# A change to a kernel

A Trainium2 kernel in raw Bass. Each change is traced through the code before it is run; then its result is given, and at the end why.

## The inputs

From the reference program:

~~~python
D_MODEL = 1024
BATCH = 1
SEQ = 128
DEPTH = 1
DEC_BATCH = 1
DEC_SEQ = 512
PAST_LEN = 128
GRID_W = 64
ROPE_BASE = 10000.0
RET_HEADS = 4
RET_DK = 128
RET_DV = 256
RET_CHUNK = 128
DIFF_HEADS = 8
DIFF_DH = 64
Q_BLOCK = 128
FFN_HIDDEN = -(-8 * D_MODEL // (3 * 256)) * 256
RET_QK_W = RET_HEADS * RET_DK
RET_V_W = RET_HEADS * RET_DV
DIFF_QK_W = DIFF_HEADS * 2 * DIFF_DH
DIFF_V_W = DIFF_HEADS * 2 * DIFF_DH
W_IN_COLS = 2 * RET_QK_W + 2 * RET_V_W + 2 * DIFF_QK_W + DIFF_V_W + 2 * D_MODEL
RMS_EPS = 1e-6
GN_EPS = 1e-5
kernel_name = "hybrid_retention_diffattn_dit_step"
~~~

The reference program's inputs, by name, type and shape:

~~~text
x_prompt: float32 [1, 128, 1024]
x_sample: float32 [1, 512, 1024]
state_ret_fwd: float32 [1, 1, 4, 128, 256]
state_ret_bwd: float32 [1, 1, 4, 128, 256]
cache_diff_k: float32 [1, 1, 128, 8, 2, 64]
cache_diff_v: float32 [1, 1, 128, 8, 128]
c: float32 [1, 1024]
c_ctx: float32 [1024]
norm1_g: float32 [1, 1024]
norm2_g: float32 [1, 1024]
w_ada: float32 [1, 1024, 6144]
b_ada: float32 [1, 6144]
w_in: float32 [1, 1024, 8192]
b_gate: float32 [1, 2048]
ret_decay_fwd: float32 [1, 4]
ret_decay_bwd: float32 [1, 4]
ret_gn_g: float32 [1, 1024]
w_ret_out: float32 [1, 1024, 1024]
diff_lambda_q1: float32 [1, 64]
diff_lambda_k1: float32 [1, 64]
diff_lambda_q2: float32 [1, 64]
diff_lambda_k2: float32 [1, 64]
diff_subln_g: float32 [1, 128]
w_diff_out: float32 [1, 1024, 1024]
w_o: float32 [1, 1024, 1024]
w_ffn_gate: float32 [1, 1024, 2816]
w_ffn_up: float32 [1, 1024, 2816]
w_ffn_down: float32 [1, 2816, 1024]
final_norm_g: float32 [1024]
~~~

## The kernel

This version passes the check below. Parts that the changes do not touch are left out, as marked.

~~~python
from contextlib import ExitStack
import numpy as np
import concourse.bass as bass
from concourse import mybir
F32 = mybir.dt.float32
F32R = mybir.dt.float32r
ACT = mybir.ActivationFunctionType
ALU = mybir.AluOpType
AX = mybir.AxisListType
P = 128
D = 1024
KT = D // P
LAT_TILES = 4
TILES = 5
LAT = LAT_TILES * P
TOK = TILES * P
HALF = TOK // 2
UC = 256
BANK = 512
RH = 4
# ... lines 21 to 38 left out
WC = 2 * UC
# ... lines 40 to 42 left out
def lay_out_phases():
    first, count, reader, before, start = {}, {}, {}, {}, {}
    unit, total = 0, {"act": 2, "dve": 2}
    last = [("act", 2), ("dve", 2)]
    for name, n, *readers in PHASES:
        first[name], count[name], reader[name] = unit, n, readers
        before[name] = list(last)
# ... lines 50 to 59 left out
            total[e] += 2 * n if same else n
        unit += n
    return first, count, reader, before, start
# ... lines 63 to 68 stand in the diff
GROUPS = 2
PER_GROUP = DH // GROUPS
QT = GROUPS + DH * LAT_TILES
DVE_KEYS = P
# ... lines 73 to 78 left out
def unit_of(name, i, par):
    return i * 2 + (FIRST[name] + par)
# ... lines 81 to 88 left out
def build(nc, a, o):
    with ExitStack() as ctx:
        arena_bytes = 205 * KB + 512
        ctx.enter_context(nc.sbuf_tensor("arena", [P, arena_bytes // 4], F32))
# ... lines 93 to 95 left out
        def small(name, shape, dt=F32):
            return ctx.enter_context(nc.sbuf_tensor(name, shape, dt))
        def sem(name):
            return ctx.enter_context(nc.semaphore(name))
        H, W, A, B, Y, M, S = 0, 40, 88, 128, 148, 168, 188
        h_hi = at("h_hi", H, [P, KT, TOK], F32R)
        h_lo = at("h_lo", H + 20, [P, KT, TOK], F32R)
        x_T = at("x_T", H + 20, [P, KT, TOK])
# ... lines 104 to 109 left out
        h2_hi = at("h2_hi", H, [P, KT, TOK], F32R)
        h2_lo = at("h2_lo", H + 20, [P, KT, TOK], F32R)
        w_raw = [at(f"w_raw{s}", W + 8 * s, [P, KT, UC]) for s in range(2)]
        w_hi = [at(f"w_hi{s}", W + 16 + 8 * s, [P, KT, UC], F32R) for s in range(2)]
        w_lo = [at(f"w_lo{s}", W + 32 + 8 * s, [P, KT, UC], F32R) for s in range(2)]
# ... lines 115 to 124 left out
        qk_r = at("qk_r", A, [P, 2 * RH, TOK])
# ... lines 126 to 142 left out
        gate_d = at("gate_d", Y, [P, KT, TOK])
        x1 = at("x1", Y, [P, TILES, D])
# ... lines 145 to 148 left out
        mixT = at("mixT", M, [P, KT, TOK])
        diag_r = at("diag_r", M, [P, TILES, P])
# ... lines 151 to 159 left out
        hf = at("hf", S + 10, [P, 3, TOK])
# ... lines 161 to 173 left out
        mod = small("mod", [P, 48, 2])
        silu_c = small("silu_c", [P, KT, 2])
        sc = small("sc", [P, KT, 2])
        stats = small("stats", [P, 40])
        rstd = small("rstd", [P, 40])
# ... lines 179 to 189 left out
        psum = ctx.enter_context(nc.psum_tensor("psum", [P, 8 * BANK], F32))
        def bank(b, n=BANK, at_=0):
            return psum[:, b * BANK + at_:b * BANK + at_ + n]
        def scores_at(n, m):
            first = 3 * (n % 2) * BANK + m * (896 if is_long(n) else 2 * BANK)
# ... lines 195 to 204 left out
        w_hi_done, w_lo_done = sem("w_hi_done"), sem("w_lo_done")
        mm_done = sem("mm_done")
        freed = {"act": sem("freed_act"), "dve": sem("freed_dve")}
# ... lines 208 to 210 left out
        ld_x1, ld_fin = sem("ld_x1"), sem("ld_fin")
# ... lines 212 to 227 left out
        norm = {n: {q: sem(f"{n}_{q}") for q in ("sums", "mean", "root", "scaled")}
                for n in ("norm1", "normy", "normo", "norm2", "normf")}
        n2t = {n: {q: sem(f"{n}_{q}") for q in ("ps", "f", "f2", "hi", "lo", "scale")} for n in ("h", "yg", "od", "h2")}
# ... lines 231 to 244 left out
        gate_sent, gate_row_in = sem("gate_sent"), sem("gate_row_in")
        mix_sum, mix_h, mix_l = sem("mix_sum"), sem("mix_h"), sem("mix_l")
        x1_done = sem("x1_done")
# ... lines 248 to 254 stand in the diff
            act.activation(w_hi[s][:, :, :], w_raw[s][:, :, :], ACT.Copy).then_inc(w_hi_done, 1)
        def dve_split(dve, unit, s):
            dve.wait_ge(w_hi_done, unit + 1)
            dve.tensor_tensor(w_lo[s][:, :, :], w_raw[s][:, :, :], w_hi[s][:, :, :].bitcast(F32),
                              ALU.subtract).then_inc(w_lo_done, 1)
        def pe_wait_unit(pe, name, i, par):
            r, val = BEFORE[name][par]
            pe.wait_ge(freed[r], val)
            per_pair = 4 if READER[name][0] == READER[name][1] else 2
            pe.wait_ge(freed[READER[name][par]], freed_after(name, i, par, 1) - per_pair)
            pe.wait_ge(w_lo_done, unit_of(name, i, par) + 1)
# ... lines 266 to 275 left out
        def T_products(pe, par, j, k, hi, lo):
            cs = slice(j * P, (j + 1) * P)
# ... lines 278 to 282 left out
        def pe_T_unit(pe, name, i, par, hi, lo, split=None):
            for j in range(2):
                for k in range(KT):
                    if split and par == 0 and j == 0:
                        pe.wait_ge(split[0], split[1] + k + 1)
                    last = T_products(pe, par, j, k, hi, lo)
                if name in ADA_FIRST and j == 1:
                    last = pe_ada_sums(pe, name, i, par)
                last.then_inc(mm_done, 1)
        def wide(w, k):
            return w[:, 2 * k:2 * k + 2, :].rearrange("p a b -> p (a b)")
        def pe_wide(pe, name, hi, lo, kt=KT, split=None):
            r, half = READER[name][0], kt // 2
# ... lines 296 to 303 left out
            def products(i, par, t, kk):
                k, ts = par * half + kk, slice(t * P, (t + 1) * P)
                for n, (w, x) in enumerate(((w_lo[par], hi), (w_hi[par], lo), (w_hi[par], hi))):
                    last = pe.matmul(bank(WIDE_BANKS[i][t]), x[:, k, ts], wide(w, kk),
                                     start=(k == 0 and n == 0), stop=(k == kt - 1 and n == 2))
                return last
# ... lines 310 to 349 left out
        def pe_dense(pe, name, unit, hi, lo, first=0, **kw):
            with pe.Fori(first, COUNT[name] // 2) as i:
                for par in range(2):
                    pe_wait_unit(pe, name, i, par)
                    unit(pe, name, i, par, hi, lo, **kw)
        def tiles_T(pe, which, src, k, pair):
# ... lines 356 to 391 stand in the diff
                if j == 1 and not own:
                    pe.wait_ge(q["lo"], KT - 1)
                for k in range(KT):
                    if j == 0 and own:
                        pe.wait_ge(q["lo"], k + 1)
                    last = T_products(pe, 0, j, k, hi, lo)
                    if j == 0 and k + 3 < KT:
                        if not own:
                            pe.wait_ge(q["lo"], k + 1)
                        block(k + 3)
                if name in ADA_FIRST and j == 1:
                    last = pe_ada_sums(pe, name, 0, 0)
                last.then_inc(mm_done, 1)
            pe_wait_unit(pe, name, 0, 1)
# ... lines 406 to 411 stand in the diff
        def first_pair_of_banks(k):
# ... lines 413 to 451 stand in the diff
                act.wait_ge(q["ps"], k + 1)
                act.activation(hi[:, k, :], in_pair(k), ACT.Copy, scale=scale(k)).then_inc(q["hi"], 1)
        def dve_to_T(dve, which, hi, lo, scale):
            for k in range(KT):
                split_T(dve, which, hi, lo, scale, k)
        def split_T(dve, which, hi, lo, scale, k):
# ... lines 458 to 475 left out
        block = ctx.enter_context(nc.Block())
        @block.sync
        def _(sp):
            w_in = a["w_in"][0].rearrange("(k p) c -> p k c", p=P)
            ada = a["w_ada"][0].rearrange("(k p) c -> p k c", p=P)
            for t in range(TILES):
                src = a["x_prompt"][0] if t == LAT_TILES else a["x_sample"][0, t * P:(t + 1) * P, :]
# ... lines 483 to 531 left out
            stream_wide("w_o", by_tile["w_o"], 0)
# ... lines 533 to 648 left out
        def _(pe):
# ... lines 650 to 760 left out
            with pe.Fori(0, RH - 1) as h:
                states_and_outputs(h, True)
            states_and_outputs(RH - 1, False)
            pe.wait_ge(r_y, AHEAD + RH * TILES)
# ... lines 765 to 771 stand in the diff
            pe_dense(pe, "q_d", pe_T_unit, h_hi, h_lo)
            pe_dense(pe, "k_d", pe_T_unit, h_hi, h_lo)
            pe_wide(pe, "v_d", h_hi, h_lo)
            pe.wait_ge(freed["act"], START["diff_out"]["act"])
# ... lines 776 to 841 left out
            pe.wait_ge(gate_cols_set, 2)
            pe.transpose(psum[0:4 * KT, 6 * BANK:6 * BANK + P], gate_cols[:, :, :, :].rearrange("p g c m -> p (g c m)"),
                         ident[:, :]).then_inc(gate_T_ps, 1)
# ... lines 845 to 855 stand in the diff
                pe_wide(pe, f"down{third}", hid_hi, hid_lo, kt=kt, split=(hid_l, tiles + AHEAD))
                tiles += kt
        @block.scalar
        def _(act):
# ... lines 860 to 863 left out
                return act.activation(prime[:, n:n + 1], ident[:, 0:1], func, **kw)
            act.wait_ge(rows_T, 1)
# ... lines 866 to 884 stand in the diff
                act.wait_ge(fin_part, TILES + min(t + 1, LAT_TILES))
                if t < LAT_TILES:
                    act.activation(y_out[:, t, :], y_out[:, t, :], ACT.Copy, scale=rstd[:, t:t + 1]).then_inc(y_done, 1)
                else:
                    act.activation(y_out[:, t, 0:WC], y_out[:, t, 0:WC], ACT.Copy, scale=rstd[:, t:t + 1]).then_inc(y_last_a, 1)
            def final_sums(i):
                for t in range(TILES):
                    block_sum("normf", 30, i, t)
                    if i == 1:
                        act.wait_ge(norm["normf"]["mean"], 1)
                        act.wait_ge(norm["normf"]["sums"], TILES + t + 1 + AHEAD)
                        act.activation(rstd[:, t:t + 1], stats[:, 2 * t + 1:2 * t + 2], ACT.Sqrt, scale=1.0 / D,
                                       bias=stats[:, 20 + t:21 + t]).then_inc(norm["normf"]["root"], 1)
                        if t:
# ... lines 899 to 907 stand in the diff
                    act.wait_ge(norm["norm1"]["sums"], n)
                act.activation(junk[:, :], x_nat[:, t, :], ACT.Square, accum_out=stats[:, t:t + 1]).then_inc(norm["norm1"]["sums"], 1)
            set_table(ACT.Sqrt)
            root("norm1", TILES)
            act.wait_ge(norm["norm1"]["scaled"], 1)
# ... lines 913 to 922 left out
            act.activation(w_hi[0][:, :, :], w_raw[0][:, :, :], ACT.Copy).then_inc(w_hi_done, 1)
            evacuate_row(1)
            def modulate_pair(p):
                q = n2t["h"]
                act.wait_ge(q["scale"], p + 1)
# ... lines 928 to 934 stand in the diff
                    act.activation(h_hi[:, k, :], hf[:, k % 3, :], ACT.Copy).then_inc(q["hi"], 1)
            modulate_pair(0)
            act_split(act, 1, 1)
            evacuate_row(2)
            act.wait_ge(kc_ps, 1)
            act.activation(kc_T[:, :, :].rearrange("p a b -> p (a b)"), psum[:, 4 * BANK:6 * BANK], ACT.Copy).then_inc(kc_done, 1)
# ... lines 941 to 946 left out
            def setup():
                act.wait_ge(setup_v, 1)
                act.activation(w_k[:, :, :], gam_c[:, :, :], ACT.Exp, scale=-1.0).then_inc(setup_a, 1)
                act.wait_ge(setup_v, 2)
                act.activation(stats[:, 8:16], gam_c[:, :, :].rearrange("p a b -> p (a b)"), ACT.Ln).then_inc(setup_a, 1)
                act.wait_ge(setup_v, 4)
                act.activation(lamv[:, 0:2], lamv[:, 0:2], ACT.Exp).then_inc(setup_a, 1)
                act.activation(gam_c[:, :, :], lg[:, :, :], ACT.Exp, scale=float(P)).then_inc(setup_a, 1)
                act.wait_ge(setup_v, 6)
                act.activation(w_k[:, :, :], w_k[:, :, :], ACT.Exp).then_inc(setup_a, 1)
                act.activation(decay[:, :, :], decay[:, :, :], ACT.Exp).then_inc(setup_a, 1)
                for n in range(2):
                    for h in range(RH):
                        act.activation(w_q[:, n, h, :], row_pos[:, n, :], ACT.Exp, scale=lg[:, n, h:h + 1]).then_inc(setup_a, 1)
            def first_dense(evacuate):
                act_split(act, 2, 0)
                evacuate(0, 0)
                evacuate(0, 1)
                for par in range(2):
                    act_split(act, unit_of("qk_r", 1, par) + 1, 1 - par)
                    if par == 0:
                        setup()
# ... lines 969 to 974 stand in the diff
            def dense_wide(name, evacuate, peel=False):
                groups = COUNT[name] // 2
                for i in range(groups):
                    if peel and i == groups - 1:
                        set_table(ACT.Sqrt)
                    act_split(act, unit_of(name, i, 0) + 1, 1)
# ... lines 981 to 991 left out
            def copy_T(name, dst, tile0, scale):
                def evacuate(i, par):
                    for j in range(2):
                        act.wait_ge(mm_done, ready(name, i, par, j))
                        act.activation(one_tile(dst, i * 4 + (tile0 + 2 * par + j)), T_tile(4 * par + 2 * j), ACT.Copy,
                                       scale=scale).then_inc(freed["act"], 1)
                return evacuate
            def copy_N(name, dst, func, after=0):
                def evacuate(i):
                    if after:
                        act.wait_ge(rope_done, after + AHEAD)
                    for t in range(TILES):
                        wait_tile(act, name, i, t)
                        if name in ADA_FIRST and t == LAT_TILES:
                            copy_ada(name, i, 1, bank(ada_wide_bank(i, 1), 4)).then_inc(ada_copied, 1)
                        act.activation(dst[:, t, i * WC:(i + 1) * WC], bank(WIDE_BANKS[i][t]), func).then_inc(freed["act"], 1)
# ... lines 1008 to 1014 left out
            def weigh_keys(h):
                act.wait_ge(r_kT, h + 1)
                for n in range(2):
                    act.activation(k_fb[:, n, :, :].rearrange("p a b -> p (a b)"), psum[:, 0:TOK], ACT.Copy,
                                   scale=w_k[:, n, bass.ds(h, 1)]).then_inc(r_kfb, 1)
            def store_and_evacuate(h, next_too):
# ... lines 1021 to 1031 left out
                for p_, c in enumerate(OUT_ORDER):
                    act.wait_ge(r_out, h * TILES + (p_ + 1))
                    act.activation(y_nat[:, c, bass.ds(h * RDV, RDV)], bank(6 + p_ % 2, RDV), ACT.Copy).then_inc(r_y, 1)
                act.wait_ge(r_ctx_out, h * 32 + 32)
            set_table(ACT.Copy).then_inc(r_y, AHEAD)
            act.wait_ge(setup_v, SETUP_DVE)
            copy_keys(0)
            weigh_keys(0)
# ... lines 1040 to 1047 stand in the diff
                    act.activation(y, y, ACT.Identity, scale=rstd[:, bass.ds(n, 1)],
                                   bias=rstd[:, bass.ds(n + RH * TILES, 1)]).then_inc(y_norm, 1)
            def gate(name, dst, col0):
                def evacuate(i, par):
                    if name == "gate_r":
                        normalize_head(i * 2 + par)
                    for j in range(2):
                        act.wait_ge(mm_done, ready(name, i, par, j))
                        if j == 1:
                            copy_ada(name, i, par)
                        tile = i * 4 + (2 * par + j)
                        act.activation(one_tile(dst, tile), T_tile(4 * par + 2 * j), ACT.Sigmoid,
# ... lines 1060 to 1066 stand in the diff
            dense("q_d", copy_T("q_d", qk_d, 0, DHD ** -0.5))
            dense("k_d", copy_T("k_d", qk_d, DH, 1.0))
            dense_wide("v_d", copy_N("v_d", v_d, ACT.Copy, after=12))
            act.wait_ge(r_ctx_out, RH * 32)
            act.wait_ge(k_ps, 1)
            act.activation(k_out[:, :], psum[:, 6 * BANK:8 * BANK], ACT.Copy).then_inc(k_copied, 1)
            def exp(n):
# ... lines 1074 to 1076 left out
                for m in range(2):
# ... lines 1078 to 1081 left out
                    for j in range(PER_GROUP):
                        at_, col = m * PER_GROUP + j, slice(j * P, (j + 1) * P)
# ... lines 1084 to 1086 left out
            def evacuate_T(n):
                size = keys_of(n)
# ... lines 1089 to 1091 left out
                if size == TOK:
                    act.activation(aT[:, n % 3, LAT_TILES, :], last_keys_T(n), ACT.Copy)
                    size = LAT
# ... lines 1095 to 1108 left out
            def mix_hi_part(i, par):
                for j in range(2):
                    act.wait_ge(mix_sum, i * 4 + (2 * par + j + 1))
                    tile = i * 4 + (2 * par + j)
                    act.activation(one_tile(mix_hi, tile), one_tile(mixT, tile), ACT.Copy).then_inc(mix_h, 1)
            dense("diff_out", mix_hi_part)
# ... lines 1115 to 1122 stand in the diff
                    for j in range(2):
                        if par == 0:
                            act.wait_ge(freed["dve"], i * 2 + START[name]["dve"])
                            act.wait_ge(mm_done, ready(name, i, 0, j))
                            act.activation(in_halves(silu_g[:, j, :]), T_tile(2 * j), ACT.Silu).then_inc(freed["act"], 1)
                        else:
                            act.wait_ge(freed["dve"], freed_after(name, i, 1, j))
                            tile = i * 2 + j
                            act.activation(hid_hi[:, bass.ds(tile, 1), :].rearrange("p a b -> p (a b)"),
                                           hid_f[:, j, :], ACT.Copy).then_inc(hid_h, 1)
# ... lines 1133 to 1139 stand in the diff
        @block.vector
        def _(dve):
            steps = [0]
            def link(ins):
                steps[0] += 1
                ins.then_inc(dve_step, 1)
                dve.wait_ge(dve_step, steps[0])
# ... lines 1147 to 1156 left out
            def norm2_mean(t0, t1):
                dve.wait_ge(norm["norm2"]["sums"], TILES + t1 + AHEAD)
                link(dve.reduce_sum(stats[:, 20 + t0:20 + t1], stats[:, 2 * t0:2 * t1].rearrange("p (t u) -> p t u", u=2), axis=AX.X))
                dve.tensor_scalar(rstd[:, t0:t1], stats[:, 20 + t0:20 + t1], 1.0 / D, RMS_EPS, ALU.mult, ALU.add).then_inc(norm["norm2"]["mean"], 1)
            def norm2_diagonal(t):
                dve.tensor_scalar(diag_r[:, t, :], ident[:, :], rstd[:, t:t + 1], None, ALU.mult).then_inc(norm["norm2"]["scaled"], 1)
            def mean(which, n, scale, eps, first=0):
                dve.tensor_scalar(rstd[:, 0:n], stats[:, first:first + n], scale, eps, ALU.mult, ALU.add).then_inc(norm[which]["mean"], 1)
# ... lines 1165 to 1181 left out
            def modulate_pair(p):
                q, two = n2t["h"], slice(2 * p, 2 * p + 2)
                dve.wait_ge(ada_cols, p + 1)
                for n, m in enumerate((SHIFT1, SCALE1)):
                    add = dve.tensor_tensor(mod[:, m + 2 * p:m + 2 * p + 2, :], shift_or_scale(p, n).rearrange("p (m s) -> p m s", s=2),
# ... lines 1187 to 1191 left out
                if p == 0:
                    dve.wait_ge(freed["dve"], 2)
                dve.scalar_tensor_tensor(sc[:, two, :], mod[:, SCALE1 + 2 * p:SCALE1 + 2 * p + 2, :], 1.0,
                                         cols[:, ROW_G1 + 2 * p:ROW_G1 + 2 * p + 2].unsqueeze(2).to_broadcast([P, 2, 2]),
                                         ALU.add, ALU.mult).then_inc(q["scale"], 1)
                dve.wait_ge(q["scale"], p + 1)
# ... lines 1198 to 1204 stand in the diff
                    dve.tensor_tensor(h_lo[:, k, :], hf[:, k % 3, :], h_hi[:, k, :].bitcast(F32), ALU.subtract).then_inc(q["lo"], 1)
            def first_ada_partial(slot, buf, use):
                dve.wait_ge(ada_a_in[buf], 16 * use)
# ... lines 1208 to 1223 left out
            def setup():
# ... lines 1225 to 1258 left out
            def ada_partial(name, i, par, ks=range(KT)):
                u = ADA_FIRST[name] + par
                for k in ks:
                    half = 2 * k // KT
                    if k % (KT // 2) == 0:
                        dve.wait_ge(ada_b_in[half], i * 32 + 16 * (u + 1))
                    ada_terms(k, par, ada_b[half][:, k % (KT // 2), :], ada_step, i * 32 + (16 + 16 * u))
            def dense(name, evacuate):
                with dve.Fori(0, COUNT[name] // 2) as i:
                    for par in range(2):
                        dve_split(dve, unit_of(name, i, par) + 1, 1 - par)
# ... lines 1270 to 1275 stand in the diff
                    for par in range(2):
                        if not (name == "down2" and i == groups - 1 and par == 1):
                            dve_split(dve, unit_of(name, i, par) + 1, 1 - par)
                        if name == "v_d" and not (i == groups - 1 and par == 1):
# ... lines 1280 to 1290 stand in the diff
                    dve.tensor_tensor(x, rope_tmp[:, :, :], swapped[:, :, :], ALU.add).then_inc(rope_done, 1)
                return evacuate
            nothing = lambda i: None
# ... lines 1294 to 1306 stand in the diff
                dve.wait_ge(r_s0, h * 32 + 32)
                for s in range(3):
                    dve.wait_ge(r_kv, h * 4 + (s + 1))
                    if s:
                        dve.wait_ge(r_state, h * 3 + s)
                    for n, (c_to, c_from) in enumerate(((s + 1, s), (2 - s, 3 - s))):
# ... lines 1313 to 1329 left out
            dve.tensor_scalar(rstd[:, 0:n], mean_var[:, :, 1], GN_EPS, None, ALU.add).then_inc(norm["normy"]["mean"], 1)
            inverse("normy", n)
            dve.scalar_tensor_tensor(rstd[:, n:2 * n], mean_var[:, :, 0], -1.0, rstd[:, 0:n], ALU.mult, ALU.mult).then_inc(norm["normy"]["scaled"], 1)
# ... lines 1333 to 1429 left out
            def mixed(i, par):
# ... lines 1431 to 1437 left out
                for j in range(2):
                    tile = i * 4 + (2 * par + j)
                    dve.wait_ge(mix_h, i * 4 + (2 * par + j + 1))
                    dve.tensor_tensor(one_tile(mix_lo, tile), one_tile(mixT, tile), one_tile(mix_hi, tile).bitcast(F32),
                                      ALU.subtract).then_inc(mix_l, 1)
            dense("diff_out", mixed)
# ... lines 1444 to 1465 stand in the diff
                            finish(i, t, n)
                return evacuate
            def inverse_of_tile(t):
                dve.wait_ge(norm["normf"]["root"], t + 1)
                dve.reciprocal(rstd[:, t:t + 1], rstd[:, t:t + 1]).then_inc(inv_done, 1)
            def finish(i, t, n):
                cs = slice(i * WC, (i + 1) * WC)
# ... lines 1473 to 1475 left out
                if i == 0 or t < LAT_TILES:
                    dve.tensor_tensor(y_out[:, t, cs], x1[:, t, cs], fin_g[:, cs], ALU.mult).then_inc(fin_part, 1)
                else:
# ... lines 1479 to 1496 stand in the diff
                def evacuate(i, par):
                    if par == 0:
                        return
                    for j in range(2):
                        dve.wait_ge(mm_done, ready(name, i, 1, j))
                        dve.wait_ge(freed["act"], freed_after(name, i, 0, j))
                        dve.wait_ge(hid_l, i * 2 + (base + AHEAD))
                        dve.tensor_tensor(in_halves(hid_f[:, j, :]), T_tile(4 + 2 * j), in_halves(silu_g[:, j, :]),
                                          ALU.mult).then_inc(freed["dve"], 1)
                    for j in range(2):
                        tile = i * 2 + j
                        dve.wait_ge(hid_h, i * 2 + (base + j + 1))
                        dve.tensor_tensor(hid_lo[:, bass.ds(tile, 1), :].rearrange("p a b -> p (a b)"), hid_f[:, j, :],
                                          hid_hi[:, bass.ds(tile, 1), :].rearrange("p a b -> p (a b)").bitcast(F32),
# ... lines 1511 to 1517 stand in the diff
    pos_r, pos_c = np.repeat(np.arange(LAT // GRID_W), GRID_W), np.tile(np.arange(GRID_W), LAT // GRID_W)
    def rotary(d):
# ... lines 1520 to 1549 left out
~~~

## The check

Each version is built for the chip and then run in the instruction-level simulator with its race detector on. The run must end, and the outputs must be finite and agree with the reference within bounds. A version can fail by a data race, a semaphore race, a deadlock, NaN or inf, wrong values, a read of memory that it has not written, or a refusal by the build. The simulator fills memory that was never written with NaN and refuses most reads of bytes that still belong to an earlier tile.

## Change 1, to the kernel above

~~~diff
--- before.py
+++ after.py
@@ -63,6 +63,8 @@
 FIRST, COUNT, READER, BEFORE, START = lay_out_phases()
 ADA_FIRST = {"gate_r": 0, "gate_d": 4, "ret_out": 8, "v_d": 12}
 AHEAD = 1
+EARLY, LATE = (0, 1, 2), (3, 4)
+SPLIT = len(EARLY) * P
 SETUP_ACT, SETUP_DVE = 14, 8
 SHIFT1, SCALE1, GATE1, SHIFT2, SCALE2, GATE2 = (KT * n for n in range(6))
 SHIFTED = ("h", "h2")
@@ -248,7 +250,7 @@
         hid_h, hid_l = sem("hid_h"), sem("hid_l")
         y_done, y_last_a, y_last_v = sem("y_done"), sem("y_last_a"), sem("y_last_v")
         fin_part, inv_done = sem("fin_part"), sem("inv_done")
-        h2_lat, diag_a, latents_inv = sem("h2_lat"), sem("diag_a"), sem("latents_inv")
+        diag_a, early_inv = sem("diag_a"), sem("early_inv")
         def act_split(act, unit, s):
             act.wait_ge(w_landed[s], (unit - s) * 8 + 16)
             act.wait_ge(mm_done, unit * 2 - 2 + AHEAD)
@@ -356,36 +358,16 @@
             for t in range(TILES):
                 last = pe.transpose(bank(pair + t // 4, P, (t % 4) * P), src[:, t, k * P:(k + 1) * P], ident[:, :])
             last.then_inc(n2t[which]["ps"], 1)
-        def scaled_tile_T(pe, k, t):
-            return pe.matmul(bank(2 + 2 * (k % 3) + t // 4, P, (t % 4) * P), x1[:, t, k * P:(k + 1) * P], diag_r[:, t, :],
-                             start=True, stop=True)
-        def pe_T_scaled(pe, blocks):
-            for k in blocks:
-                for t in range(LAT_TILES):
-                    if k == 0 and t == 0:
-                        pe.wait_ge(diag_a, 2)
-                    if k == 0 and t == 2:
-                        pe.wait_ge(norm["norm2"]["scaled"], 2)
-                    last = scaled_tile_T(pe, k, t)
-                last.then_inc(h2_lat, 1)
-            for k in blocks:
-                if k == 0:
-                    pe.wait_ge(norm["norm2"]["scaled"], 3)
-                scaled_tile_T(pe, k, LAT_TILES).then_inc(n2t["h2"]["ps"], 1)
         def pe_T_and_dense(pe, which, src, name, hi, lo, by_block=None):
             q = n2t[which]
             def block(k):
                 if by_block is not None:
                     pe.wait_ge(by_block[k % 2], k // 2 + 1)
-                if which == "h2":
-                    pe_T_scaled(pe, (k,))
-                else:
-                    tiles_T(pe, which, src, k, 2 + 2 * (k % 3))
-            if which == "h2":
-                pe_T_scaled(pe, range(3))
-            else:
-                for k in range(3):
-                    block(k)
+                tiles_T(pe, which, src, k, 2 + 2 * (k % 3))
+            for k in range(3):
+                if which == "yg":
+                    pe.wait_ge(freed["act"], START[name]["act"] - 2 + k)
+                block(k)
             pe_wait_unit(pe, name, 0, 0)
             own = which != "yg"
             for j in range(2):
@@ -406,6 +388,52 @@
             pe.wait_ge(q["lo"], KT)
             pe_T_unit(pe, name, 0, 1, hi, lo)
             pe_dense(pe, name, pe_T_unit, hi, lo, first=1)
+        def pe_norm2_and_dense(pe):
+            q = n2t["h2"]
+            def transposed(k, tiles):
+                for n, t in enumerate(tiles):
+                    last = pe.matmul(bank(4 + k % 4, P, n * P), x1[:, t, k * P:(k + 1) * P], diag_r[:, t, :], start=True, stop=True)
+                last.then_inc(q["ps"], 1)
+            def early(k):
+                if k == 0:
+                    pe.wait_ge(diag_a, len(EARLY))
+                if k < 4:
+                    pe.wait_ge(freed["dve"], START["up0"]["dve"] - 3 + k)
+                elif k < 6:
+                    pe.wait_ge(q["f"], k - 3)
+                else:
+                    pe.wait_ge(q["f2"], k - 5)
+                transposed(k, EARLY)
+            def late(k):
+                if k == 0:
+                    pe.wait_ge(norm["norm2"]["scaled"], len(LATE))
+                if k >= 4:
+                    pe.wait_ge(q["f"], k - 1)
+                pe.wait_ge(q["f2"], k + 3)
+                transposed(k, LATE)
+            def products(k, h):
+                for j in range(2):
+                    cs = slice(j * P, (j + 1) * P)
+                    for n, (w, x) in enumerate(((w_lo[0], h2_hi), (w_hi[0], h2_lo), (w_hi[0], h2_hi))):
+                        last = pe.matmul(bank(2 * j + h, HALF), w[:, k, cs], x[:, k, h * HALF:(h + 1) * HALF],
+                                         start=(k == 0 and n == 0), stop=(k == KT - 1 and n == 2))
+                    if h == 1 and k == KT - 1:
+                        last.then_inc(mm_done, 1)
+            for k in range(3):
+                early(k)
+            pe_wait_unit(pe, "up0", 0, 0)
+            for k in range(KT):
+                pe.wait_ge(q["lo"], k + 1)
+                products(k, 0)
+                early(k + 3) if k + 3 < KT else late(k + 3 - KT)
+            for k in range(KT):
+                pe.wait_ge(q["lo"], KT + k + 1)
+                products(k, 1)
+                if k + 3 < KT:
+                    late(k + 3)
+            pe_wait_unit(pe, "up0", 0, 1)
+            pe_T_unit(pe, "up0", 0, 1, h2_hi, h2_lo)
+            pe_dense(pe, "up0", pe_T_unit, h2_hi, h2_lo, first=1)
         def in_pair(k):
             pair = 2 + 2 * (k % 3)
             return psum[:, pair * BANK:pair * BANK + TOK]
@@ -413,39 +441,25 @@
             return psum[:, 2 * (k % 3) * BANK:2 * (k % 3) * BANK + TOK]
         def shift_or_scale(pair, kind):
             return bank(7, 4, 8 * pair + 4 * kind)
-        def modulated(which, shift, k, c, cs):
-            x = x_T[:, k, :] if which == "h" else in_pair(k)
-            return hf[:, k % 3, cs], x[:, cs], sc[:, k, c:c + 1], mod[:, shift + k, c:c + 1]
-        def act_to_T_shifted(act, which, hi, shift):
-            q = n2t[which]
-            def modulate(k):
-                act.wait_ge(q["ps"], k + 1)
-                if k >= 3:
-                    act.wait_ge(q["lo"], k - 2)
-                out, x, scale, bias = modulated(which, shift, k, 1, slice(LAT, TOK))
-                act.activation(out, x, ACT.Identity, scale=scale, bias=bias).then_inc(q["f"], 1)
-            act.wait_ge(q["scale"], 1)
-            modulate(0)
-            for k in range(KT):
-                if k + 1 < KT:
-                    modulate(k + 1)
+        def modulated(k, c, cs):
+            return hf[:, k % 3, cs], x_T[:, k, cs], sc[:, k, c:c + 1], mod[:, SHIFT1 + k, c:c + 1]
+        def norm2_block(k, c, first, size, at_):
+            return (hf[:, k % 3, first:first + size], bank(4 + k % 4, size, at_), sc[:, k, c:c + 1],
+                    mod[:, SHIFT2 + k, c:c + 1])
+        def norm2_high(act, k, part):
+            q, cs = n2t["h2"], (slice(SPLIT, TOK) if part else slice(0, SPLIT))
+            if part:
+                act.wait_ge(q["f"], 2 + k + 1)
+                act.wait_ge(q["f2"], 6 + k + 1)
+            elif k < 2:
                 act.wait_ge(q["f"], k + 1)
-                act.wait_ge(q["f2"], k + 1)
-                act.activation(hi[:, k, :], hf[:, k % 3, :], ACT.Copy).then_inc(q["hi"], 1)
-        def dve_to_T_shifted(dve, which, hi, lo, shift):
-            q = n2t[which]
-            dve.wait_ge(q["scale"], 1)
-            for k in range(KT + 1):
-                if k < KT:
-                    dve.wait_ge(h2_lat if which == "h2" else q["ps"], k + 1)
-                    if k >= 3:
-                        dve.wait_ge(q["lo"], k - 2)
-                    out, x, scale, bias = modulated(which, shift, k, 0, slice(0, LAT))
-                    dve.tensor_scalar(out, x, scale, bias, ALU.mult, ALU.add).then_inc(q["f2"], 1)
-                if k >= 1:
-                    dve.wait_ge(q["hi"], k)
-                    dve.tensor_tensor(lo[:, k - 1, :], hf[:, (k - 1) % 3, :], hi[:, k - 1, :].bitcast(F32),
-                                      ALU.subtract).then_inc(q["lo"], 1)
+            else:
+                act.wait_ge(q["f2"], k - 1)
+            act.activation(h2_hi[:, k, cs], hf[:, k % 3, cs], ACT.Copy).then_inc(q["hi"], 1)
+        def norm2_low(dve, k, part):
+            q, cs = n2t["h2"], (slice(SPLIT, TOK) if part else slice(0, SPLIT))
+            dve.wait_ge(q["hi"], KT * part + k + 1)
+            dve.tensor_tensor(h2_lo[:, k, cs], hf[:, k % 3, cs], h2_hi[:, k, cs].bitcast(F32), ALU.subtract).then_inc(q["lo"], 1)
         def act_to_T(act, which, hi, scale):
             q = n2t[which]
             for k in range(KT):
@@ -765,7 +779,6 @@
             pe.wait_ge(r_state, RH * 3)
             pe.wait_ge(r_ctx, RH)
             pe_dense(pe, "gate_r", pe_T_unit, h_hi, h_lo)
-            pe.wait_ge(freed["act"], START["gate_d"]["act"])
             pe.wait_ge(y_gated, RH)
             pe_T_and_dense(pe, "yg", y_nat, "gate_d", h_hi, h_lo)
             pe_dense(pe, "ret_out", pe_T_unit, yg_hi, yg_lo)
@@ -845,11 +858,10 @@
             pe.wait_ge(gate_T_set, 1)
             pe_T_and_dense(pe, "od", o_nat, "diff_out", od_hi, od_lo, by_block=(norm["normo"]["scaled"], od_scaled))
             pe_wide(pe, "w_o", mix_hi, mix_lo, split=(mix_l, 0))
-            pe.wait_ge(freed["dve"], START["up0"]["dve"])
             tiles = 0
             for third in range(3):
                 if third == 0:
-                    pe_T_and_dense(pe, "h2", x1, "up0", h2_hi, h2_lo)
+                    pe_norm2_and_dense(pe)
                 else:
                     pe_dense(pe, f"up{third}", pe_T_unit, h2_hi, h2_lo)
                 kt = COUNT[f"up{third}"]
@@ -866,19 +878,29 @@
             act.activation(cols[:, :], bank(6, ROWS), ACT.Copy).then_inc(cols_ready, 1)
             for n, row in enumerate((ROW_C, ROW_CCTX)):
                 act.activation(silu_c[:, :, n], bank(6, KT, row), ACT.Silu).then_inc(freed["act"], 1)
+            def root(which, n, first=0, done=1):
+                act.wait_ge(norm[which]["mean"], done)
+                act.activation(rstd[:, first:n], rstd[:, first:n], ACT.Sqrt).then_inc(norm[which]["root"], 1)
             def block_sum(which, done0, i, t):
                 act.wait_ge(x1_done, done0 + TILES * i + t + 1 + AHEAD)
                 act.wait_ge(norm[which]["sums"], i * TILES + t + AHEAD)
                 act.activation(junk2[:, 0:WC], x1[:, t, i * WC:(i + 1) * WC], ACT.Square,
                                accum_out=stats[:, t * 2 + i:t * 2 + i + 1]).then_inc(norm[which]["sums"], 1)
             def norm2_sums(i):
+                q = n2t["h2"]
                 for t in range(TILES):
-                    if i == 1 and t == LAT_TILES:
-                        act.wait_ge(norm["norm2"]["mean"], 1)
-                        act.activation(rstd[:, 0:LAT_TILES], rstd[:, 0:LAT_TILES], ACT.Sqrt).then_inc(norm["norm2"]["root"], 1)
-                        act.wait_ge(latents_inv, 1)
-                        for d in range(2):
+                    if i == 1 and t == LATE[0]:
+                        root("norm2", SPLIT // P)
+                        act.wait_ge(early_inv, 1)
+                        for d in EARLY:
                             act.activation(diag_r[:, d, :], ident[:, :], ACT.Copy, scale=rstd[:, d:d + 1]).then_inc(diag_a, 1)
+                    if i == 1 and t == LATE[1]:
+                        act.wait_ge(q["scale"], 1)
+                        for k in range(2):
+                            out, x, scale, bias = norm2_block(k, 0, 0, SPLIT, 0)
+                            act.wait_ge(q["ps"], k + 1)
+                            act.activation(out, x, ACT.Identity, scale=scale, bias=bias).then_inc(q["f"], 1)
+                            norm2_high(act, k, 0)
                     block_sum("norm2", 0, i, t)
             def final_tile(t):
                 act.wait_ge(inv_done, t + 1)
@@ -899,9 +921,6 @@
                             final_tile(t - 1)
                 if i == 1:
                     final_tile(LAT_TILES)
-            def root(which, n, first=0, done=1):
-                act.wait_ge(norm[which]["mean"], done)
-                act.activation(rstd[:, first:n], rstd[:, first:n], ACT.Sqrt).then_inc(norm[which]["root"], 1)
             for n, t in enumerate((0, 2, 4)):
                 act.wait_ge(ld_x[t], 16)
                 if n:
@@ -928,7 +947,7 @@
                 for k in (2 * p, 2 * p + 1):
                     if k >= 3:
                         act.wait_ge(q["lo"], k - 2)
-                    out, x, scale, bias = modulated("h", SHIFT1, k, 1, slice(LAT, TOK))
+                    out, x, scale, bias = modulated(k, 1, slice(LAT, TOK))
                     act.activation(out, x, ACT.Identity, scale=scale, bias=bias).then_inc(q["f"], 1)
                     act.wait_ge(q["f"], k + 1)
                     act.wait_ge(q["f2"], k + 1)
@@ -969,6 +988,14 @@
                     evacuate(1, par)
             def dense(name, evacuate):
                 with act.Fori(0, COUNT[name] // 2) as i:
+                    for par in range(2):
+                        act_split(act, unit_of(name, i, par) + 1, 1 - par)
+                        evacuate(i, par)
+            def dense_after_split(name, evacuate):
+                evacuate(0, 0)
+                act_split(act, unit_of(name, 0, 1) + 1, 0)
+                evacuate(0, 1)
+                with act.Fori(1, COUNT[name] // 2) as i:
                     for par in range(2):
                         act_split(act, unit_of(name, i, par) + 1, 1 - par)
                         evacuate(i, par)
@@ -1040,8 +1067,8 @@
             with act.Fori(0, RH - 1) as h:
                 store_and_evacuate(h, True)
             store_and_evacuate(RH - 1, False)
+            act_split(act, unit_of("gate_r", 0, 0) + 1, 1)
             root("normy", RH * TILES)
-            act.wait_ge(norm["normy"]["scaled"], 1)
             def normalize_head(h):
                 for t in range(TILES):
                     n, y = h * TILES + t, y_nat[:, t, bass.ds(h * RDV, RDV)]
@@ -1060,7 +1087,8 @@
                                        bias=cols[:, bass.ds(tile + (ROW_BGATE + col0), 1)]).then_inc(freed["act"], 1)
                 return evacuate
             set_table(ACT.Sigmoid)
-            dense("gate_r", gate("gate_r", mixT, 0))
+            act.wait_ge(norm["normy"]["scaled"], 1)
+            dense_after_split("gate_r", gate("gate_r", mixT, 0))
             act_to_T(act, "yg", yg_hi, gn_gain)
             dense("gate_d", gate("gate_d", gate_d, KT))
             dense("ret_out", lambda i, par: None)
@@ -1115,8 +1143,20 @@
             set_table(ACT.Copy).then_inc(norm["norm2"]["sums"], AHEAD)
             set_table(ACT.Sqrt)
             dense_wide("w_o", norm2_sums)
-            root("norm2", TILES, LAT_TILES, 2)
-            act_to_T_shifted(act, "h2", h2_hi, SHIFT2)
+            for k in range(2, KT):
+                norm2_high(act, k, 0)
+                if k == 3:
+                    root("norm2", TILES, LATE[0], 2)
+                if k == 4:
+                    act_split(act, unit_of("up0", 0, 0) + 1, 1)
+            for k in range(KT):
+                q = n2t["h2"]
+                if k >= 3:
+                    act.wait_ge(q["lo"], KT + k - 2)
+                out, x, scale, bias = norm2_block(k, 1, LAT, P, P)
+                act.wait_ge(q["ps"], KT + k + 1)
+                act.activation(out, x, ACT.Identity, scale=scale, bias=bias).then_inc(q["f"], 1)
+                norm2_high(act, k, 1)
             def up(third):
                 name = f"up{third}"
                 def evacuate(i, par):
@@ -1133,7 +1173,7 @@
                 return evacuate
             set_table(ACT.Silu)
             for third in range(3):
-                dense(f"up{third}", up(third))
+                (dense if third else dense_after_split)(f"up{third}", up(third))
                 if third == 2:
                     set_table(ACT.Copy).then_inc(norm["normf"]["sums"], AHEAD)
                 dense_wide(f"down{third}", final_sums if third == 2 else lambda i: None, peel=third == 2)
@@ -1198,7 +1238,7 @@
                 for k in (2 * p, 2 * p + 1):
                     if k >= 3:
                         dve.wait_ge(q["lo"], k - 2)
-                    out, x, scale, bias = modulated("h", SHIFT1, k, 0, slice(0, LAT))
+                    out, x, scale, bias = modulated(k, 0, slice(0, LAT))
                     dve.tensor_scalar(out, x, scale, bias, ALU.mult, ALU.add).then_inc(q["f2"], 1)
                 for k in (2 * p, 2 * p + 1):
                     dve.wait_ge(q["hi"], k + 1)
@@ -1270,6 +1310,14 @@
                         if name in ADA_FIRST:
                             ada_partial(name, i, par)
                         evacuate(i, par)
+            def dense_after_split(name, evacuate):
+                evacuate(0, 0)
+                dve_split(dve, unit_of(name, 0, 1) + 1, 0)
+                evacuate(0, 1)
+                with dve.Fori(1, COUNT[name] // 2) as i:
+                    for par in range(2):
+                        dve_split(dve, unit_of(name, i, par) + 1, 1 - par)
+                        evacuate(i, par)
             def dense_wide(name, evacuate):
                 groups = COUNT[name] // 2
                 for i in range(groups):
@@ -1280,11 +1328,12 @@
                             ada_partial(name, i + par, 1 - par)
                     evacuate(i)
             def rotate(name, qk, first, tile0, swaps, before):
-                def evacuate(i, par):
+                def evacuate(i, par, meanwhile=lambda: None):
                     x = qk[:, bass.ds(i * 4 + (tile0 + 2 * par), 2), 0:LAT]
                     dve.wait_ge(freed["act"], freed_after(name, i, par, 1))
                     dve.wait_ge(rope_done, i * 2 + (first + par + AHEAD))
                     dve.tensor_tensor(rope_tmp[:, :, :], x, rope[:, 0:1, :].to_broadcast([P, 2, LAT]), ALU.mult).then_inc(rope_mul, 1)
+                    meanwhile()
                     dve.wait_ge(rope_in, i * (32 * swaps) + (before + 16 * swaps * (par + 1)))
                     dve.tensor_tensor(swapped[:, :, :], swapped[:, :, :], rope[:, 1:2, :].to_broadcast([P, 2, LAT]), ALU.mult).then_inc(rope_mul, 1)
                     dve.wait_ge(rope_mul, i * 4 + (2 * (first + par) + 2))
@@ -1294,13 +1343,12 @@
             dve.wait_ge(ld_rope, 16)
             rotate_first = rotate("qk_r", qk_r, 0, 0, 2, 0)
             dve_split(dve, 2, 0)
-            rotate_first(0, 0)
+            rotate_first(0, 0, lambda: dve_split(dve, 3, 1))
+            setup()
             rotate_first(0, 1)
-            for par in range(2):
-                dve_split(dve, unit_of("qk_r", 1, par) + 1, 1 - par)
-                if par == 0:
-                    setup()
-                rotate_first(1, par)
+            dve_split(dve, 4, 0)
+            rotate_first(1, 0)
+            rotate_first(1, 1)
             dense_wide("v_r", nothing)
             dense_wide("g_r", nothing)
             with dve.Fori(0, RH) as h:
@@ -1444,22 +1492,26 @@
             def residual(name, g, done0):
                 def evacuate(i):
                     cs = slice(i * WC, (i + 1) * WC)
+                    if name == "w_o" and i == 0:
+                        dve.wait_ge(ld_x1, 32)
+                        dve.wait_ge(gate_row_in, 16)
+                    if name == "down2" and i == 0:
+                        dve.wait_ge(ld_fin, 16)
                     if name == "down2" and i == 1:
                         dve.wait_ge(norm["normf"]["sums"], TILES + AHEAD)
                         dve.tensor_scalar(stats[:, 20:20 + TILES], stats[:, 0:2 * TILES].rearrange("p (t u) -> p t u", u=2)[:, :, 0],
                                           1.0 / D, RMS_EPS, ALU.mult, ALU.add).then_inc(norm["normf"]["mean"], 1)
                     for t in range(TILES):
                         n = done0 + TILES * i + t
-                        if name == "w_o" and i == 1 and t == LAT_TILES:
-                            norm2_mean(0, LAT_TILES)
+                        if name == "w_o" and i == 1 and t == LATE[0]:
+                            norm2_mean(0, LATE[0])
+                            dve.wait_ge(norm["norm2"]["root"], 1)
+                            dve.reciprocal(rstd[:, 0:LATE[0]], rstd[:, 0:LATE[0]]).then_inc(early_inv, 1)
                         wait_tile(dve, name, i, t)
                         if n >= 2:
                             dve.wait_ge(x1_done, n - 1 + AHEAD)
                         dve.tensor_tensor(gated[:, n % 2, :], bank(WIDE_BANKS[i][t]), gate_row[:, 2 * g + t // LAT_TILES, cs],
                                           ALU.mult).then_inc(freed["dve"], 1)
-                        if name == "w_o" and i == 1 and t == LAT_TILES:
-                            dve.wait_ge(norm["norm2"]["root"], 1)
-                            dve.reciprocal(rstd[:, 0:LAT_TILES], rstd[:, 0:LAT_TILES]).then_inc(latents_inv, 1)
                         dve.wait_ge(freed["dve"], START[name]["dve"] + TILES * i + t + 1)
                         dve.tensor_tensor(x1[:, t, cs], x1[:, t, cs], gated[:, n % 2, :], ALU.add).then_inc(x1_done, 1)
                         if name == "down2":
@@ -1479,18 +1531,43 @@
                     inverse_of_tile(t)
                     dve.wait_ge(inv_done, TILES)
                     dve.scalar_tensor_tensor(y_out[:, t, cs], x1[:, t, cs], rstd[:, t:t + 1], fin_g[:, cs], ALU.mult, ALU.mult).then_inc(y_last_v, 1)
-            dve.wait_ge(ld_x1, 32)
-            dve.wait_ge(gate_row_in, 16)
-            dve.wait_ge(ld_fin, 16)
             dense_wide("w_o", residual("w_o", 0, 0))
-            dve.wait_ge(latents_inv, 1)
-            norm2_diagonal(2)
-            norm2_diagonal(3)
-            norm2_mean(LAT_TILES, TILES)
-            dve.wait_ge(norm["norm2"]["root"], 2)
-            link(dve.reciprocal(rstd[:, LAT_TILES:TILES], rstd[:, LAT_TILES:TILES]))
-            norm2_diagonal(LAT_TILES)
-            dve_to_T_shifted(dve, "h2", h2_hi, h2_lo, SHIFT2)
+            def norm2_modulated(k, part):
+                q = n2t["h2"]
+                if k >= 3:
+                    dve.wait_ge(q["lo"], KT * part + k - 2)
+                out, x, scale, bias = norm2_block(k, 0, SPLIT, P, 0) if part else norm2_block(k, 0, 0, SPLIT, 0)
+                dve.wait_ge(q["ps"], KT * part + k + 1)
+                dve.tensor_scalar(out, x, scale, bias, ALU.mult, ALU.add).then_inc(q["f2"], 1)
+            def half_split(unit, s, half):
+                ks = slice(half * KT // 2, (half + 1) * KT // 2)
+                dve.wait_ge(w_hi_done, unit + 1)
+                last = dve.tensor_tensor(w_lo[s][:, ks, :], w_raw[s][:, ks, :], w_hi[s][:, ks, :].bitcast(F32), ALU.subtract)
+                if half:
+                    last.then_inc(w_lo_done, 1)
+                else:
+                    link(last)
+            second = unit_of("up0", 0, 0) + 1
+            for k in range(KT):
+                norm2_low(dve, k, 0)
+                if k + 2 < KT:
+                    norm2_modulated(k + 2, 0)
+                if k == 2:
+                    norm2_mean(LATE[0], TILES)
+                if k == 3:
+                    dve.wait_ge(norm["norm2"]["root"], 2)
+                    link(dve.reciprocal(rstd[:, LATE[0]:TILES], rstd[:, LATE[0]:TILES]))
+                    for t in LATE:
+                        norm2_diagonal(t)
+                if k == 5:
+                    half_split(second, 1, 0)
+            norm2_modulated(0, 1)
+            for k in range(KT):
+                if k + 1 < KT:
+                    norm2_modulated(k + 1, 1)
+                norm2_low(dve, k, 1)
+                if k == 0:
+                    half_split(second, 1, 1)
             def hidden(third):
                 name = f"up{third}"
                 base = sum(COUNT[f"up{n}"] for n in range(third))
@@ -1511,7 +1588,7 @@
                                           ALU.subtract).then_inc(hid_l, 1)
                 return evacuate
             for third in range(3):
-                dense(f"up{third}", hidden(third))
+                (dense if third else dense_after_split)(f"up{third}", hidden(third))
                 dense_wide(f"down{third}", residual(f"down{third}", 1, 2 * TILES * (third + 1)))
 def shape_constants():
     f = np.float32
~~~

### Trace

1. The diff, in order.
- Constants: `EARLY`, `LATE`, `SPLIT` = 384. Semaphores `h2_lat`, `latents_inv` go and `early_inv` comes.
- PE: "yg" transposes wait per block. `pe_norm2_and_dense` uses banks 0-3 for products and 4-7 for transposes.
- Helpers `norm2_block`, `norm2_high`, `norm2_low` touch hf, h2_hi, h2_lo.
- The wait on `START["gate_d"]` and the wait on `START["up0"]` leave PE.
- ACT: `root` moves up, `norm2_sums` does more, `dense_after_split` is added, the gate_r split moves earlier, and early and late loops follow w_o.
- DVE: the first rotations are reordered, load waits move into `residual`, early and late loops come, and one weight split is halved.

2. "yg" waits. `START[name]["act"] - 2 + k` gives START-2, -1, 0 for blocks 0, 1, 2, which write bank pairs 2-3, 4-5, 6-7. The last gate_r unit (par 1) is read by ACT from `T_tile(4 * par + 2 * j)`, tiles 4 and 6. At START-2 only those two reads remain, so pair 2-3 is free; START-1 frees tile 4, START frees tile 6. `copy_ada` precedes the j=1 release. The bank of the ada sums is left out. The printed pairs agree.

3. gate_r split. `act_split(act, unit_of("gate_r", 0, 0) + 1, 1)` with U as that first unit waits mm_done 2(U+1)-2+1 = 2U+1, which the units before U supply. The loop previously did this split at i=0, par=0; `dense_after_split` omits exactly that one and resumes with U+2 in slot 0. The count of w_hi_done is unchanged. The "scaled" wait still stands before `normalize_head`. Closed.

4. First rotations. Can the split of unit 3 inside `rotate_first(0, 0)` wait for ever? It needs w_hi_done 4. ACT does `act_split(2, 0)`, both evacuations of group 0, then the split of 3, which needs mm_done 5, units 0 and 1. None of these waits for a rotation in a printed line. DVE `setup()` then meets ACT `setup()`, which follows that split. Split 4 needs unit 2 finished, whose w_lo came from split 2. Order 2, 3, 4 is kept. The body of DVE setup is left out.

5. Moved loads. `ld_x1` 32 and `gate_row_in` 16 now precede the first product of w_o, inside `evacuate(0)`; `ld_fin` precedes the first `finish` of down2. x1, gate_row and fin_g are awaited before their printed DVE uses.

6. The early statistic. DVE at i=1, t=3 runs `norm2_mean(0, 3)`, waiting sums 5+3+1 = 9. ACT's sum for t=2 makes 9, counting the initial AHEAD. ACT at t=3 waits mean 1, does Sqrt, root becomes 1; DVE inverts, early_inv becomes 1; ACT writes three diagonals, diag_a 3. DVE then handles tiles 3 and 4 without needing ACT. No cycle.

7. Early transposes. PE waits diag_a 3, then freed["dve"] START-3, -2, -1, START for banks 4, 5, 6, 7. `WIDE_BANKS` is left out, so the exact match to tiles cannot be shown. Banks 0-3 follow `pe_wait_unit` and q["lo"] 1, which DVE posts only after the whole of w_o. x1 tiles 0-2 are final by the diag_a chain.

8. ACT's early blocks 0 and 1 come before its sum of tile 4. Could they overwrite data PE still reads for w_o? They wait ps 1 and 2, posted by transposes queued after every w_o matmul; the Trainium skill's TensorE page states that matmuls start and complete in order. sc and mod follow scale 1. What shares hf's bytes then is in left-out lines.

9. Early counts: f is 1, 2 (ACT, k=0, 1); f2 is 1..6 (DVE, k=2..7). `norm2_high` for k>=2 waits f2 k-1: k=2 needs 1, k=7 needs 6. Bank reuse: early(4) waits f 1, early(5) f 2, early(6) f2 1, early(7) f2 2, the readers of blocks 0, 1, 2, 3. hf slot k%3 waits lo k-2: k=3 needs lo 1, block 0. All agree.

10. Middle trips. DVE k=2 posts mean 2; ACT k=3 does the second root; DVE k=3 waits root 2, and its low(3) needs hi 4, which ACT posts before that root. Diagonals 3 and 4 make scaled 2, met by late(0) at PE trip 5. At DVE k=5 `half_split` needs w_hi_done from ACT's split at k=4, which needs only mm_done 2U+1 and the landed weights. The first half is linked, and only the second posts w_lo_done, awaited on PE first by `pe_wait_unit(pe, "up0", 0, 1)`.

11. Late counts: f is 3..10, f2 7..14, ps, hi and lo 9..16. late(0) waits f2 3, the reader of early block 4 in bank 4. late(4) waits f 3 and f2 7, both readers of late 0; late(7) waits f 6 and f2 10, the readers of late 3. DVE block 3 needs ps 12, late(3) after products(0, 1), needing lo 9, already posted. Block 7 needs ps 16, after products(4, 1) at lo 13, which low(4) posts before it. No cycle.

12. Columns. Late tile 3 lies at bank offset 0, read by DVE into hf 384:512; tile 4 at offset 128, read by ACT into 512:640 with c=1. These areas are disjoint from the early 0:384. `norm2_high` late waits f 3+k and f2 7+k, both writers.

13. Is the shared late bank a conflict? ACT and DVE read disjoint columns of bank 4+k%4, both after ps 9+k, and nothing orders the two reads. Formerly tile 4 sat in a second bank. The Trainium skill's PSUM page says such read pairs collide on silicon. The check is the simulator's; two reads leave no stale value in a dependency sense, and whether its detector counts read against read is not stated. PE writes and reads of these banks are ordered by steps 9 and 11. This stays open as a possible B.

14. Products. Each bank 2j+h starts at k=0, n=0 and stops at k=7; mm_done rises once for j=0 and once for j=1, both at h=1. T unit (0,1) writes banks 4-7 after lo 16, hence after all late reads. DVE and ACT `dense_after_split` both resume at U+2, slot 0.

15. Forecast: counts, slots and columns all close. The riskiest new access is late(k) reusing bank 4+k%4, closed by `pe.wait_ge(q["f2"], k + 3)` with `q["f"]` at k-1. The unordered pair of reads in step 13 is the one remaining way to fail; a pass is the likelier result.

Verdict before the run: it passes the check (chance of passing: 66 in 100).

### Result

The version failed with a data race.

~~~text
PsumBankConflict: PSUM bank conflict (core 0): DVE READ(psum) and the earlier Activation READ(psum) both use PSUM bank 4, partitions 0-31, and nothing orders them: the earlier instruction is Activation instruction #462 and engine DVE is only synchronized with Activation instructions through #461.
Prior Instruction I-8373 : ACT Activation wait:S[h2_ps]>=9 out=[dt.float32@hf_116_set+512:[[1920, 128], [1, 128]]] in=[dt.float32@psum_set+2176:[[4096, 128], [1, 128]], dt.float32@mod_set+49:[[96, 128], [1, 1]], dt.float32@sc_set+1:[[16, 128], [1, 1]], 0] func=ActivationFunctionType.Identity  update:S[h2_f]++1
Current Instruction I-10628 : DVE TensorScalarPtr wait:S[h2_ps]>=9 out=[dt.float32@hf_116_set+384:[[1920, 128], [1, 128]]] in=[dt.float32@psum_set+2048:[[4096, 128], [1, 128]], dt.float32@sc_set:[[16, 128], [1, 1]], dt.float32@mod_set+48:[[96, 128], [1, 1]]] op0=AluOpType.mult reverse0=False op1=AluOpType.add reverse1=False apply_transpose=False is_tensor_scalar_addr=False is_scalar_tensor_tensor=False is_tensor_tensor_scan=False negate_second_output=False  update:S[h2_f2]++1
~~~

## Trying a fix

Step 13 found it. After `h2_ps` 9, ACT reads bank 4 at `psum_set+2176` and DVE at `psum_set+2048`; nothing orders the two. All eight late blocks repeat this. ACT must wait for `f2` 7+k, needed by `norm2_high` anyway, before its read.

~~~diff
--- before.py
+++ after.py
@@ -1155,4 +1155,5 @@
                     act.wait_ge(q["lo"], KT + k - 2)
                 out, x, scale, bias = norm2_block(k, 1, LAT, P, P)
+                act.wait_ge(q["f2"], 6 + k + 1)
                 act.wait_ge(q["ps"], KT + k + 1)
                 act.activation(out, x, ACT.Identity, scale=scale, bias=bias).then_inc(q["f"], 1)
~~~

Late block k raises `f2` to 7+k after DVE's read, so ACT's read of that bank follows it. DVE's late read never waits for `f` itself; `late(4)` needs `f` 3, whose ACT block needs only `f2` 7, already posted. No cycle appears, and no count or space changes. The remaining risk is a fault after late block 0 that the stopped run hid, such as in `half_split` or the resumed loops. Chance of passing: 87 in 100.

The patched version passed the check.

The run confirms the order in all late blocks; the patched version was not run on a chip. It cures the fault and gives up the overlap of the two reads of one block. "ACT must wait" is too strong: by the printed lines DVE could wait for `f` 3+k instead, untried. "needs only `f2` 7" is false: that ACT block also waits for `ps` 9. The later `f2` wait in `norm2_high` is now redundant.

## Why change 1 failed

The Trainium skill's PSUM page gives the rule: two engines may not access one bank and quadrant at once, reads against reads and disjoint columns included. Before the change layout protected the pair, since tile 4 began at column `LAT`, 512, of `in_pair`, in the next bank. By that page, overlapping reads on a chip raise `PSUM_COLLISION` and mostly return wrong data; not run.

The trace in hindsight. Step 13 found the exact pair and left it open: "two reads leave no stale value in a dependency sense, and whether its detector counts read against read is not stated". The list of outcomes names a data race without saying what counts as one, and the result reports the bank conflict as one.

The PSUM page cited in that step says that colliding readers mostly get wrong data, so the first half of the quoted sentence is no comfort either. Listing ACT's wait, `q["ps"], KT + k + 1`, beside DVE's equal one, `q["ps"], KT * part + k + 1` with `part` 1, shows nothing between the two reads.

Step 12 settles the hf writes and does not speak of two engines in one bank. Step 15 rightly names the pair of step 13 as the remaining way to fail; its choice of `late(k)` reusing a bank as the riskiest access, and "a pass is the likelier result", were the wrong weighing. The recounted numbers in steps 6, 9, 10 and 11 hold.

To carry over. When a change packs PSUM tiles that different engines access into one bank, look for waits, direct or through other engines, that order those engines' accesses to the same bank and quadrant, reads against reads included, even where the columns are disjoint.
